# Four-layer network with window attention, pooling, Fourier, gated and full attention mixers

A Trainium2 kernel in raw Bass, and a series of changes to it. Each change is traced through the code, then its result is given.

The kernel keeps the activations transposed in `self.x`, with features on the 128 partitions, and runs two blocks of two layers whose mixers and feed-forward steps add into it. Large products go through `Stream`, which fetches weight tiles with `sync` DMAs, splits them into high and low parts, multiplies them on the tensor engine and hands the PSUM result to a `consume` function. In `window_attention` four query blocks of 128 tokens each score eight heads in the order `HEAD_ORDER`, apply a softmax with a maximum and a sink term, transpose the probabilities into `pt` and multiply them by `v`. Ordering is explicit: every counted instruction increments the semaphore of its counter (one per compute engine, others for DMAs) and returns a `Ticket`, and `Program.wait` makes an engine wait for the values of the tickets it is given, skipping `None` and values already waited for.

## The inputs

The reference program's inputs, by name, type and shape:

~~~text
x: float32 [1, 512, 1024]
c: float32 [1, 1024]
positions: int32 [1, 512]
ada_w: float32 [2, 1024, 6144]
ada_b: float32 [2, 6144]
ln_g: float32 [2, 2, 1024]
ln_b: float32 [2, 2, 1024]
ab_w_in: float32 [1, 1024, 2816]
ab_w_out: float32 [1, 1024, 1024]
hgrn_lb_raw: float32 [1, 512]
hgrn_norm_g: float32 [1, 128]
attn_sinks: float32 [1, 8]
pool_w: float32 [1, 4, 256, 256]
pool_scale: float32 [1, 1024]
ffn_w_up: float32 [2, 1024, 5632]
ffn_conv_w: float32 [2, 3, 2816]
ffn_conv_b: float32 [2, 2816]
ffn_w_down: float32 [2, 2816, 1024]
c_2: float32 [1, 1024]
ctx_2: float32 [1, 256, 1024]
c_ctx_2: float32 [1024]
w_mod_2: float32 [2, 1024, 6144]
b_mod_2: float32 [2, 6144]
g_norm_mix_2: float32 [2, 1024]
g_norm_ffn_2: float32 [2, 1024]
g_norm_final_2: float32 [1024]
w_even_in_2: float32 [1, 1024, 2064]
w_gla_gate_2: float32 [1, 2, 16, 256]
b_gla_gate_2: float32 [1, 2, 256]
g_gla_out_2: float32 [1, 512]
w_even_out_2: float32 [1, 1024, 1024]
w_qkv_2: float32 [1, 1024, 1536]
g_q_2: float32 [1, 128]
g_k_2: float32 [1, 128]
w_att_out_2: float32 [1, 1024, 1024]
w_ffn_up_2: float32 [2, 1024, 5632]
w_ffn_conv_2: float32 [2, 3, 5632]
b_ffn_conv_2: float32 [2, 5632]
w_ffn_down_2: float32 [2, 2816, 1024]
~~~

## The kernel

This version passes the check below. Parts that the changes do not touch are left out, as marked.

~~~python
from contextlib import ExitStack, contextmanager
import numpy as np
import concourse.bass as bass
from concourse import mybir
F32 = mybir.dt.float32
F32R = mybir.dt.float32r
I32 = mybir.dt.int32
U8 = mybir.dt.uint8
ALU = mybir.AluOpType
ACT = mybir.ActivationFunctionType
AX = mybir.AxisListType
P = 128
D = 1024
KD = D // P
CTX, LAT = 256, 512
TALL = CTX + LAT
CHUNK = 128
LEVELS = 7
F_FF = 2816
FT = F_FF // P
FG = FT // 2
NMOD = 6 * KD
BANK = 512
ALPHA = 4.0 ** 0.25
LN_EPS, RMS_EPS, EPS = 1e-5, 1e-6, 1e-6
NEG = -1.0e30
TWO_PI = 2.0 * np.pi
LATS = slice(CTX, TALL)
HEAD_ORDER = [0, 2, 4, 6, 1, 3, 5, 7]
class Ticket:
    def __init__(self, counter, value, loop):
        self.counter, self.value, self.loop = counter, value, loop
class Counter:
    def __init__(self, name, sem):
        self.name, self.sem, self.value = name, sem, 0
class Loop:
    def __init__(self, index, count, strides):
        self.index, self.count, self.strides, self.closed = index, count, strides, False
class Program:
    def __init__(self, nc, ctx):
# ... lines 41 to 43 left out
        for name in ("pe", "act", "dve", "pool", "w0", "w1", "m0", "m1", "load", "store", "early"):
            self.counters[name] = Counter(name, ctx.enter_context(nc.semaphore(f"done_{name}")))
    def wait(self, engine, *tickets):
        due = []
        for t in tickets:
            if t is None:
                continue
            value = t.value
            if t.loop is not None and t.loop.closed:
                value += (t.loop.count - 1) * t.loop.strides.get(t.counter.name, 0)
            inside = t.loop is not None and not t.loop.closed
            key = (engine, t.counter.name, inside)
            if self.waited.get(key, -1) >= value:
                continue
            self.waited[key] = value
            if inside:
                value = self.engines[engine].snap(value + t.loop.index * t.loop.strides.get(t.counter.name, 0))
            due.append((t.counter.sem, value))
        for sem, value in due:
            self.engines[engine].wait_ge(sem, value)
    def previous(self, t):
        return Ticket(t.counter, t.value - t.loop.strides[t.counter.name], t.loop)
    def done(self, name, instruction, step=1):
        c = self.counters[name]
        instruction.then_inc(c.sem, step)
        c.value += step
        return Ticket(c, c.value, self.loop)
    def at(self, name):
        return Ticket(self.counters[name], self.counters[name].value, self.loop)
    def pe(self, instruction):
        return self.done("pe", instruction)
    def act(self, instruction):
        return self.done("act", instruction)
    def dve(self, instruction):
        return self.done("dve", instruction)
    def pool(self, instruction):
        return self.done("pool", instruction)
    @contextmanager
# ... lines 82 to 92 left out
class Kernel:
    def __init__(self, nc, ctx, ins, out):
# ... lines 95 to 100 left out
        sb = lambda name, shape, dt=F32: ctx.enter_context(nc.sbuf_tensor(name, shape, dt))
        self.x = sb("x", [P, KD, TALL])
        self.h_hi = sb("h_hi", [P, KD, TALL], F32R)
        self.h_lo = sb("h_lo", [P, KD, TALL], F32R)
        self.w_raw = [sb(f"w_raw{i}", [P, FG * P]) for i in range(2)]
        self.w_hi = [sb(f"w_hi{i}", [P, FG * P], F32R) for i in range(2)]
# ... lines 107 to 112 left out
        self.mean = sb("mean", [P, LAT])
        self.rstd = sb("rstd", [P, TALL])
        self.gain = sb("gain", [P, 2, KD])
        self.tmp = [sb(f"tmp{i}", [P, LAT]) for i in range(2)]
        self.ps = ctx.enter_context(nc.psum_tensor("ps", [P, 8, BANK], F32))
        self.x_done = self.h_done = self.gain_read = self.bank_free = self.mods_made = None
        self.x_tile, self.sq_free, self.tmp_free = [None] * KD, [None, None], [None, None]
    def col(self, name, i=0, n=1):
        at = SMALL[name][0] + i
        return self.small[:, at:at + n]
    def load(self, dst, src, *after):
        p = self.p
        p.wait("sp", *after)
        return p.done("load", self.nc.sync.dma_start(dst, src), 16)
def _small_table():
    sizes = [("c1", 8), ("cc2", 8), ("c2", 8), ("ada_b", 96), ("mod_b", 96), ("ln_g", 32), ("ln_b", 32),
             ("lb_raw", 4), ("norm_g", 1), ("pool_scale", 8), ("fcw", 2 * 3 * FT), ("fcb", 2 * FT),
             ("gmix", 16), ("gffn", 16), ("gfin", 8), ("bgate", 4), ("ggla", 4), ("gq", 1), ("gk", 1),
             ("cw2", 2 * 3 * 2 * FT), ("cb2", 2 * 2 * FT), ("inv_freq", 1), ("sinks", 8)]
    table, at = {}, 0
    for name, n in sizes:
        table[name] = (at, n)
        at += n
    return table, at
SMALL, SMALL_COLS = _small_table()
def segments(tokens):
    both = [(0, CTX, 0), (CTX, LAT, 1)]
    return both if tokens == TALL else both[1:]
class Stream:
    def __init__(self, k, name, first, count, kt, hi, lo, tokens, token_major=False):
# ... lines 143 to 149 left out
    def fetch(self, n, where):
        k, p = self.k, self.k.p
        s = where
        tile = n if isinstance(n, int) else k.nc.sync.snap(n + self.first)
        p.wait("sp", k.free_w[s])
        cols = self.kt * P
        return p.done(f"w{s}", k.nc.sync.dma_start(k.w_raw[s][:, 0:cols], self.dram(tile)), 16)
    def split(self, s, loaded):
        k, p = self.k, self.k.p
        cols = self.kt * P
        raw, hi, lo = (t[s][:, 0:cols] for t in (k.w_raw, k.w_hi, k.w_lo))
        p.wait("act", loaded, k.free_hl[s])
        high = p.act(k.nc.scalar.activation(hi, raw, ACT.Copy))
        p.wait("dve", high)
# ... lines 164 to 166 left out
    def product(self, s, low, ps):
        k, p, nc = self.k, self.k.p, self.k.nc
        p.wait("pe", low, *k.free_ps[s], *self.ready)
        wh = k.w_hi[s][:, 0:self.kt * P].rearrange("p (k n) -> p k n", n=P)
        wl = k.w_lo[s][:, 0:self.kt * P].rearrange("p (k n) -> p k n", n=P)
# ... lines 172 to 189 left out
    def step(self, n, s, consume, has_next, has_fetch):
# ... lines 191 to 198 left out
        self.ready = ()
    def start(self, *ready):
        k = self.k
        self.ready = ready
# ... lines 203 to 234 left out
class Stages(Kernel):
    def constants(self):
        p, nc, ins = self.p, self.nc, self.ins
        self.load(self.small[:, :], ins["small"])
        self.load(self.ident[:, :], ins["ident"])
        self.load(self.x[:, :, LATS], ins["x"])
        self.consts = self.load(self.x[:, :, 0:CTX], ins["ctx"])
        self.ones_set = p.pool(nc.gpsimd.memset(self.ones[:, :], 1.0))
    def conditioning(self, ctx):
        p, nc = self.p, self.nc
        per = 4
        raw = [ctx.enter_context(nc.sbuf_tensor(f"m_raw{i}", [P, per, KD, P], F32)) for i in range(2)]
        c = ctx.enter_context(nc.sbuf_tensor("c_act", [P, 3, KD], F32))
# ... lines 248 to 251 left out
        for block, (name, ncol, c0) in enumerate((("ada_w", 1, 0), ("w_mod", 2, 1))):
# ... lines 253 to 257 left out
            def one(n, s):
                if not isinstance(n, int):
                    n = nc.sync.snap(n)
                p.wait("sp", state["read"][s])
                at = src[n, :, :] if isinstance(n, int) else src[bass.ds(n, 1), :, :].rearrange("o p c -> (o p) c")
                loaded = p.done(f"m{s}", nc.sync.dma_start(raw[s][:, :, :, :].rearrange("p f k n -> p (f k n)"), at), 16)
                p.wait("pe", loaded, state["freed"][s])
                for f in range(per):
                    for kk in range(KD):
# ... lines 267 to 303 left out
    def residual(self, block, layer, m, tokens, gate=None):
        x_ready = self.x_done
        def consume(n, s, ps, product):
            p, nc = self.p, self.nc
            p.wait("dve", product, x_ready if isinstance(n, int) else None)
            for t0, tn, bank in segments(tokens):
                g = self.mod(block, layer, m, n, seg=bank) if gate is None else gate(n)
                x = self.x[:, n if isinstance(n, int) else bass.ds(n, 1), t0:t0 + tn]
                if not isinstance(n, int):
                    x = x.rearrange("p o t -> p (o t)")
                done = p.dve(nc.vector.scalar_tensor_tensor(x, ps[:, bank, 0:tn], g, x, ALU.mult, ALU.add))
            self.x_done = done
            return (done,)
        return consume
    def column_sum(self, src, t0, tn, bank, square):
        p, nc = self.p, self.nc
        p.wait("pe", self.ones_set, self.bank_free)
        for f in range(KD):
            value = src[:, f, t0:t0 + tn]
            if square:
                p.wait("act", self.x_done, self.sq_free[f % 2], self.tmp_free[f % 2])
                squared = p.act(nc.scalar.activation(self.tmp[f % 2][:, 0:tn], value, ACT.Square))
                p.wait("pe", squared)
                value = self.tmp[f % 2][:, 0:tn]
            else:
                p.wait("pe", self.x_done)
            last = nc.tensor.matmul(self.ps[:, bank, 0:tn], self.ones[:, :], value, start=f == 0, stop=f == KD - 1)
            if square or f == KD - 1:
                last = p.pe(last)
                self.sq_free[f % 2] = last if square else self.sq_free[f % 2]
        return last
# ... lines 335 to 344 left out
    def layer_norm(self, which):
        p, nc = self.p, self.nc
        t0, tn = CTX, LAT
        mean = self.mean[:, 0:tn]
        summed = self.column_sum(self.x, t0, tn, 6, False)
        p.wait("dve", summed)
        p.wait("act", summed)
        made = self.bank_free = p.dve(nc.vector.tensor_scalar(mean, self.ps[:, 6, 0:tn], 1.0 / D, None, ALU.mult))
        for f in range(KD):
            x = self.x[:, f, t0:t0 + tn]
            p.wait("dve", made)
            self.x_done = p.dve(nc.vector.tensor_tensor(x, x, mean, ALU.subtract))
        summed = self.column_sum(self.x, t0, tn, 7, True)
        rstd = self.reciprocal_root(t0, tn, 7, summed, D, LN_EPS)
        for f in range(KD):
            x = self.x[:, f, t0:t0 + tn]
            p.wait("dve", rstd)
            scaled = p.dve(nc.vector.tensor_tensor(x, x, self.rstd[:, t0:t0 + tn], ALU.mult))
            p.wait("act", scaled)
            self.x_tile[f] = p.act(nc.scalar.activation(x, x, ACT.Identity, scale=self.col("ln_g", which * KD + f),
                                                        bias=self.col("ln_b", which * KD + f)))
        self.x_done = self.x_tile[KD - 1]
    def modulate1(self, layer, m, plain=None):
        p, nc = self.p, self.nc
        for f in range(KD):
            x = self.x[:, f, LATS]
            h = self.tmp[f % 2][:, 0:LAT] if plain is None else plain[:, f, :]
            p.wait("act", self.x_tile[f], self.mods_made, self.tmp_free[f % 2], self.sq_free[f % 2])
            made = p.act(nc.scalar.activation(h, x, ACT.Identity, scale=self.mod(0, layer, m + 1, f),
                                              bias=self.mod(0, layer, m, f)))
            if plain is None:
                self.h_done = self.tmp_free[f % 2] = self.split(f, CTX, LAT, h, made)
            else:
                self.h_done = made
            p.wait("pool", made)
            self.x_tile[f] = p.pool(nc.gpsimd.tensor_scalar(x, x, ALPHA, None, ALU.mult))
        self.x_done = self.x_tile[KD - 1]
    def rms_modulate(self, layer, m, gain, tokens):
        p, nc = self.p, self.nc
        for t0, tn, bank in segments(tokens):
            gains = self.gain[:, bank, :]
            p.wait("dve", self.mods_made, self.gain_read)
            gained = p.dve(nc.vector.tensor_tensor(gains, self.mods2[:, layer, (m + 1) * KD:(m + 2) * KD, bank],
                                                   self.col(gain, layer * KD, KD), ALU.mult))
            summed = self.column_sum(self.x, t0, tn, 6 + bank, True)
            rstd = self.reciprocal_root(t0, tn, 6 + bank, summed, D, EPS)
            for f in range(KD):
                x, h = self.x[:, f, t0:t0 + tn], self.tmp[f % 2][:, 0:tn]
                p.wait("dve", rstd, self.tmp_free[f % 2], self.sq_free[f % 2])
                scaled = p.dve(nc.vector.tensor_tensor(h, x, self.rstd[:, t0:t0 + tn], ALU.mult))
                p.wait("act", gained, scaled)
                made = p.act(nc.scalar.activation(h, h, ACT.Identity, scale=self.gain[:, bank, f:f + 1],
                                                  bias=self.mod(1, layer, m, f, seg=bank)))
                self.h_done = self.tmp_free[f % 2] = self.split(f, t0, tn, h, made)
        self.gain_read = made
    def ffn(self, block, layer, tokens):
        p, nc = self.p, self.nc
        with ExitStack() as ctx:
            sb = lambda name, shape, dt=F32: ctx.enter_context(nc.sbuf_tensor(f"{name}_{block}{layer}", shape, dt))
# ... lines 404 to 497 left out
    def keep_token_major(self, dst, tokens, n0=0):
        tiles = tokens // P
        def consume(n, s, ps, product):
            p, nc = self.p, self.nc
            p.wait("act", product, self.z_free)
            for b in range((tiles + 3) // 4):
                m = min(4, tiles - 4 * b)
                self.z_done = p.act(nc.scalar.activation(
                    dst[:, 4 * b:4 * b + m, (n0 + n) * P:(n0 + n + 1) * P],
                    ps[:, b, 0:m * P].rearrange("p (t f) -> p t f", f=P), ACT.Copy))
            return (self.z_done,)
        return consume
    def straight(self, name, first, count, kt, hi, lo, tokens, consume, token_major=False, **strides):
        st = Stream(self, name, first, count, kt, hi, lo, tokens, token_major)
        st.start(self.h_done)
        st.run(consume, **strides)
    def decayed_products(self, levels, att, masks, q, k, b, comb, width, heads_of, ready, backward, first_mask):
        p, nc = self.p, self.nc
        n_tok = width
# ... lines 517 to 541 left out
    def load_masks(self, masks, name, att, after):
# ... lines 543 to 545 left out
        loaded = self.load(wide, self.ins[name], after)
        p.wait("pool", loaded)
        packed = p.pool(nc.gpsimd.tensor_copy(masks[:, :, :], wide))
        p.wait("pool", packed)
        return packed, p.pool(nc.gpsimd.memset(att[:, :, :], 0.0))
    def products_to(self, att, pairs, units, made, mask):
# ... lines 552 to 568 left out
    def even_mixer1(self):
        p, nc, ins = self.p, self.nc, self.ins
        self.z_free = None
        NC = LAT // CHUNK
        with ExitStack() as ctx:
            sb = lambda name, shape, dt=F32: ctx.enter_context(nc.sbuf_tensor(name, shape, dt))
            z = sb("z1", [P, 16, LAT])
            zk = sb("zk1", [P, 1, LAT])
            v = sb("v1", [P, NC, 5 * P])
            self.straight("in1", 0, 16, KD, self.h_hi, self.h_lo, LAT, self.keep(z, LAT), act=2)
            self.straight("in1", 16, 1, KD, self.h_hi, self.h_lo, LAT, self.keep(zk, LAT))
            self.straight("in1", 17, 5, KD, self.h_hi, self.h_lo, LAT, self.keep_token_major(v, LAT), token_major=True)
            z_done = self.z_done
            self.hgrn(ins, z, v, z_done)
            self.window_attention(ins, z, zk, v, z_done)
            self.straight("out1", 0, KD, KD, self.h_hi, self.h_lo, LAT, self.residual(0, 0, 2, LAT), dve=2)
    def hgrn(self, ins, z, v, z_done):
        p, nc = self.p, self.nc
        H, NC = 4, LAT // CHUNK
        W = H * LAT
        with ExitStack() as ctx:
            sb = lambda name, shape, dt=F32: ctx.enter_context(nc.sbuf_tensor(name, shape, dt))
# ... lines 591 to 633 left out
            logs = p.act(nc.scalar.activation(f, f, ACT.Ln))
            p.wait("dve", logs, loaded)
            for h in range(H):
                at = slice(h * LAT, (h + 1) * LAT)
# ... lines 638 to 729 left out
    def window_attention(self, ins, z, zk, v, z_done):
        p, nc = self.p, self.nc
        NB, QT, NQ = LAT // P, 4, 8
        with ExitStack() as ctx:
            sb = lambda name, shape, dt=F32: ctx.enter_context(nc.sbuf_tensor(name, shape, dt))
# ... lines 735 to 739 left out
            mask = sb("wmask", [P, 2 * P])
            s = sb("scores1", [P, NQ, 2 * P])
            pt = sb("probs1t", [P, 2 * NQ, P])
            m, rs, es = sb("wm", [P, NQ]), sb("wrs", [P, NQ]), sb("wes", [P, NQ])
            o = sb("wo", [P, QT, LAT])
            self.load(rot[:, :, :], ins["rot1"], self.h_done)
            self.load(mask[:, :], ins["wmask"])
            loaded = self.load(pos_i[:, :], ins["positions"].to_broadcast([P, LAT]))
            p.wait("dve", loaded, self.h_done)
            made = p.dve(nc.vector.tensor_copy(ang[:, :], pos_i[:, :]))
            p.wait("dve", made)
            angles = p.dve(nc.vector.tensor_scalar(ang[:, :], ang[:, :], self.col("inv_freq"), None, ALU.mult))
            parts = [6.28125, 0.0019350051879882812, 3.0199159819e-07]
            for dst, quarter in ((sin, 0.0), (cos, 0.25)):
                p.wait("dve", angles)
                made = p.dve(nc.vector.tensor_scalar(turns[:, :], ang[:, :], float(1.0 / TWO_PI), quarter, ALU.mult, ALU.add))
                p.wait("dve", made)
                made = p.dve(nc.vector.tensor_scalar(turns[:, :], turns[:, :], 12582912.0, -12582912.0, ALU.add, ALU.add))
                src = ang
                for part in parts:
                    p.wait("dve", made)
                    made = p.dve(nc.vector.scalar_tensor_tensor(dst[:, :], turns[:, :], -part, src[:, :], ALU.mult, ALU.add))
                    src = dst
                p.wait("dve", made)
                made = p.dve(nc.vector.tensor_scalar(dst[:, :], dst[:, :], quarter * TWO_PI, 3.1415925, ALU.add, ALU.min))
                p.wait("dve", made)
                angles = made = p.dve(nc.vector.tensor_scalar(dst[:, :], dst[:, :], -3.1415925, None, ALU.max))
                p.wait("act", made)
                tables = p.act(nc.scalar.activation(dst[:, :], dst[:, :], ACT.Sin))
            rotated, roped = [], None
            for j in range(QT + 1):
                x = z[:, 12 + j, :] if j < QT else zk[:, 0, :]
                bank = 4 + j % 2
                p.wait("pe", loaded, z_done, rotated[j - 2] if j > 1 else self.h_done)
                got = p.pe(nc.tensor.matmul(self.ps[:, bank, :], rot[:, 0, :], x, start=True, stop=True))
                p.wait("dve", got, tables, roped)
                made = p.dve(nc.vector.tensor_tensor(turns[:, :], self.ps[:, bank, :], sin[:, :], ALU.mult))
                rotated.append(made)
                made2 = p.dve(nc.vector.tensor_tensor(x, x, cos[:, :], ALU.mult))
                p.wait("dve", made2, made)
                roped = p.dve(nc.vector.tensor_tensor(x, x, turns[:, :], ALU.add))
            for g in range(2):
                p.wait("pe", roped, *rotated)
                got = p.pe(nc.tensor.matmul(self.ps[:, 4 + g, :], rot[:, 1 + g, :], zk[:, 0, :], start=True, stop=True))
                p.wait("act", got)
                keys = p.act(nc.scalar.activation(kk[:, g, :], self.ps[:, 4 + g, :], ACT.Copy))
            free = keys
            order = HEAD_ORDER
            for n in range(NB):
                k0 = max(n - 1, 0) * P
                nk = (n + 1) * P - k0
                m0 = 2 * P - nk
                p.wait("pe", roped, free)
                for i, h in enumerate(order):
                    rows = slice((h % 2) * 64, (h % 2) * 64 + 64)
                    last = nc.tensor.matmul(self.ps[:, 4 + i // 2, (i % 2) * 256:(i % 2) * 256 + nk],
                                            z[rows, 12 + h // 2, n * P:(n + 1) * P], kk[rows, h // 4, k0:k0 + nk],
                                            start=True, stop=True)
                scored = p.pe(last)
                got = self.ps[:, 4:8, :].rearrange("p b (i k) -> p (b i) k", k=256)[:, :, 0:nk]
                sn = s[:, :, 0:nk]
                p.wait("dve", scored, free)
                made = p.dve(nc.vector.scalar_tensor_tensor(sn, got, 64 ** -0.5,
                             mask[:, m0:2 * P].unsqueeze(1).to_broadcast([P, NQ, nk]), ALU.mult, ALU.add))
                p.wait("dve", made)
                made = p.dve(nc.vector.tensor_reduce(m[:, :], sn, AX.X, ALU.max))
                p.wait("dve", made)
                made = p.dve(nc.vector.tensor_tensor(m[:, :], m[:, :], self.col("sinks", 0, NQ), ALU.max))
                p.wait("dve", made)
                p.dve(nc.vector.tensor_tensor(es[:, :], self.col("sinks", 0, NQ), m[:, :], ALU.subtract))
                made = p.dve(nc.vector.tensor_tensor(sn, sn, m[:, :].unsqueeze(2).to_broadcast([P, NQ, nk]), ALU.subtract))
                p.wait("act", made)
                p.act(nc.scalar.activation(es[:, :], es[:, :], ACT.Exp))
                made = p.act(nc.scalar.activation(sn, sn, ACT.Exp))
                p.wait("dve", made)
                made = p.dve(nc.vector.tensor_reduce(rs[:, :], sn, AX.X, ALU.add))
                p.wait("dve", made)
                made = p.dve(nc.vector.tensor_tensor(rs[:, :], rs[:, :], es[:, :], ALU.add))
                p.wait("dve", made)
                made = p.dve(nc.vector.reciprocal(rs[:, :], rs[:, :]))
                p.wait("dve", made)
                probs = p.dve(nc.vector.tensor_tensor(sn, sn, rs[:, :].unsqueeze(2).to_broadcast([P, NQ, nk]), ALU.mult))
                nkb = nk // P
                p.wait("pe", probs)
                for i in range(NQ):
                    for j in range(nkb):
                        u = i * nkb + j
                        last = nc.tensor.matmul(self.ps[:, 4 + u // 4, (u % 4) * P:(u % 4 + 1) * P], sn[:, i, j * P:(j + 1) * P],
                                                self.ident[:, :], is_transpose=True, start=True, stop=True)
                turned = p.pe(last)
                nu = NQ * nkb
                p.wait("act", turned)
                moved = p.act(nc.scalar.activation(pt[:, 0:nu, :],
                              self.ps[:, 4:4 + nu // 4, :].rearrange("p b (i t) -> p (b i) t", t=P), ACT.Copy))
                p.wait("pe", moved)
                for i, h in enumerate(order):
                    rows = slice((h % 2) * 64, (h % 2) * 64 + 64)
                    for j in range(nkb):
                        last = nc.tensor.matmul(self.ps[rows, 4, (h // 2) * P:(h // 2 + 1) * P],
                                                v[:, k0 // P + j, (h // 4) * 64:(h // 4) * 64 + 64], pt[:, i * nkb + j, :],
                                                start=j == 0, stop=j == nkb - 1)
                mixed = p.pe(last)
                p.wait("act", mixed)
                free = p.act(nc.scalar.activation(o[:, :, n * P:(n + 1) * P],
                                                  self.ps[:, 4, :].rearrange("p (i t) -> p i t", t=P), ACT.Copy))
            for f in range(QT):
                self.h_done = self.split(4 + f, CTX, LAT, o[:, f, :], free)
            self.att_free = [self.h_done, self.h_done]
    def pool_mixer(self, layer):
        p, nc, ins = self.p, self.nc, self.ins
        with ExitStack() as ctx:
            sb = lambda name, shape, dt=F32: ctx.enter_context(nc.sbuf_tensor(name, shape, dt))
            h, recip = sb("pool_h", [P, KD, LAT]), sb("pool_recip", [P, 4, LAT])
            gate, wins = sb("pool_gate", [P, KD]), [sb(f"pool_win{i}", [P, LAT]) for i in range(4)]
            loaded = self.load(recip[:, :, :], ins["recip"], self.x_done)
            self.modulate1(layer, 0, plain=h)
            p.wait("dve", self.mods_made)
            gated = p.dve(nc.vector.tensor_tensor(gate[:, :], self.mods1[:, layer, 2 * KD:3 * KD], self.col("pool_scale", 0, KD), ALU.mult))
            p.wait("dve", self.h_done, loaded)
            self.h_done = None
            for f in range(KD):
                src = h[:, f, :]
                made = None
                for d in range(f // 2 + 1):
                    w = 1 << d
                    dst = wins[d % 2 + 2 * (f % 2)][:, :]
                    p.wait("dve", made, self.tmp_free[f % 2])
                    p.dve(nc.vector.tensor_tensor(dst[:, w:], src[:, w:], src[:, 0:LAT - w], ALU.add))
                    made = p.dve(nc.vector.tensor_copy(dst[:, 0:w], src[:, 0:w]))
                    src = dst
                p.wait("dve", made)
                made = p.dve(nc.vector.tensor_tensor(src, src, recip[:, f // 2, :], ALU.mult))
                p.wait("dve", made)
                made = p.dve(nc.vector.tensor_tensor(src, src, h[:, f, :], ALU.subtract))
                self.h_done = self.tmp_free[f % 2] = self.split(f, CTX, LAT, src, made)
            for g in range(4):
                at = slice(2 * g, 2 * g + 2)
                self.straight("pool", 2 * g, 2, 2, self.h_hi[:, at, :], self.h_lo[:, at, :], LAT,
                              self.shifted(self.residual(0, layer, 2, LAT, gate=lambda n: gate[:, n:n + 1]), 2 * g))
    def shifted(self, consume, by):
        return lambda n, s, ps, product: consume(n + by, s, ps, product)
    def even_mixer2(self):
        p, nc, ins = self.p, self.nc, self.ins
        T = TALL
        with ExitStack() as ctx:
            sb = lambda name, shape, dt=F32: ctx.enter_context(nc.sbuf_tensor(name, shape, dt))
            z = sb("z2", [P, 9, T])
            v = sb("v2", [P, T // P, 4 * P])
            self.z_free = self.h_done
            self.straight("in2", 0, 9, KD, self.h_hi, self.h_lo, T, self.keep(z, T), act=4)
            self.straight("in2", 9, 4, KD, self.h_hi, self.h_lo, T, self.keep_token_major(v, T), token_major=True)
            with ExitStack() as inner:
                u = inner.enter_context(nc.sbuf_tensor("u2", [P, 4, T], F32))
                self.straight("in2", 13, 4, KD, self.h_hi, self.h_lo, T, self.keep(u, T))
                self.fourier(inner, u, self.z_done)
            self.gla(z, v)
            self.straight("out2", 0, KD, KD, self.h_hi, self.h_lo, T, self.residual(1, 0, 2, T), dve=4)
    def fourier(self, ctx, u, z_done):
        p, nc, ins = self.p, self.nc, self.ins
        sb = lambda name, shape, dt=F32: ctx.enter_context(nc.sbuf_tensor(name, shape, dt))
# ... lines 900 to 907 left out
        for g in range(4):
            p.wait("pe", loaded, z_done, done, self.att_free[0], self.att_free[1])
            for t in range(TALL // P):
                last = nc.tensor.matmul(self.ps[:, 4 + t // 2, (t % 2) * 256:(t % 2) * 256 + 256],
                                        u[:, g, t * P:(t + 1) * P], feat[:, :], start=True, stop=True)
            got = p.pe(last)
            p.wait("act", got, done)
            rows = p.act(nc.scalar.activation(a[:, :, :], self.ps[:, 4:7, :].rearrange("p b (i c) -> p (b i) c", c=2 * P), ACT.Copy))
            p.wait("pe", rows)
# ... lines 917 to 924 left out
            got = p.pe(last)
            p.wait("act", got, done)
            p.act(nc.scalar.activation(f[:, 0:CTX], self.ps[:, 4, 0:CTX], ACT.Copy))
            made = p.act(nc.scalar.activation(f[:, CTX:TALL], self.ps[:, 5, 0:LAT], ACT.Copy))
# ... lines 929 to 931 left out
    def gla(self, z, v):
        p, nc, ins = self.p, self.nc, self.ins
        T, H, NC = TALL, 4, TALL // CHUNK
        W = 2 * T
        with ExitStack() as ctx:
            sb = lambda name, shape, dt=F32: ctx.enter_context(nc.sbuf_tensor(name, shape, dt))
# ... lines 938 to 956 left out
            for d in range(2):
                p.wait("pe", loaded, free, self.h_done)
                for f in range(2):
                    for t0, tn, bank in segments(T):
# ... lines 961 to 980 left out
                made = p.dve(nc.vector.tensor_scalar(loga[:, :], loga[:, :], 1.0 / 16.0, None, ALU.mult))
                p.wait("dve", made, loaded)
                for f in range(2):
                    at = slice(f * T, (f + 1) * T)
# ... lines 985 to 1030 left out
            orders = [list(range(NC)), list(range(lat0 - 1, -1, -1)) + list(range(NC - 1, lat0 - 1, -1))]
            p.wait("pool", q_done)
            for d in range(2):
                for f in range(2):
# ... lines 1035 to 1083 left out
    def attention(self):
        p, nc, ins = self.p, self.nc, self.ins
        T, NH, NKV, NT = TALL, 8, 2, LAT // P
        NS = T // P
        with ExitStack() as ctx:
            sb = lambda name, shape, dt=F32: ctx.enter_context(nc.sbuf_tensor(name, shape, dt))
            q, k = sb("aq", [P, NH, LAT]), sb("ak", [P, NKV, T])
            v = sb("av", [P, NS, NKV * P])
            cos, sin, rot = sb("acos", [P, LAT]), sb("asin", [P, LAT]), sb("arot", [P, P])
            s, pt = sb("ascores", [P, 2, NT, T]), sb("aprobs", [P, NS, LAT])
            nm, rs = sb("anm", [P, 2 * NT]), sb("ars", [P, 2 * NT])
            turned = sb("aturn", [P, LAT])
            o = sb("ao", [P, 2, LAT])
            self.z_free = self.h_done
            self.load(cos[:, :], ins["cos2"], self.h_done)
            self.load(sin[:, :], ins["sin2"])
            loaded = self.load(rot[:, :], ins["rot2"])
            self.straight("qkv", 0, 8, KD, self.h_hi, self.h_lo, LAT, self.keep(q, LAT), act=2)
            self.straight("qkv", 8, 2, KD, self.h_hi, self.h_lo, T, self.keep(k, T), act=4)
            self.straight("qkv", 10, 2, KD, self.h_hi, self.h_lo, T, self.keep_token_major(v, T), token_major=True)
            z_done = self.z_done
            h_read = self.free_hl[1 - self.slot]
            roped = None
            for j in range(NKV + NH):
                x, gain = (k[:, j, :], self.col("gk")) if j < NKV else (q[:, j - NKV, :], self.col("gq"))
                parts = [(t0, tn) for t0, tn, _ in segments(T)] if j < NKV else [(0, LAT)]
                for t0, tn in parts:
                    xs = x[:, t0:t0 + tn]
                    rstd = self.head_norm(xs, j, 4 + j % 2, P, EPS, z_done, tn)
                    p.wait("dve", rstd)
                    normed = p.dve(nc.vector.scalar_tensor_tensor(xs, xs, gain, self.rstd[:, 0:tn], ALU.mult, ALU.mult))
                    self.rstd_free = normed
                    ready = normed
                    if tn == LAT:
                        p.wait("pe", normed, loaded, rs_free if j else None)
                        got = p.pe(nc.tensor.matmul(self.ps[:, 6, :], rot[:, :], xs, start=True, stop=True))
                        p.wait("dve", got, loaded, roped)
                        made = rs_free = p.dve(nc.vector.tensor_tensor(turned[:, :], self.ps[:, 6, :], sin[:, :], ALU.mult))
                        made2 = p.dve(nc.vector.tensor_tensor(xs, xs, cos[:, :], ALU.mult))
                        p.wait("dve", made, made2)
                        ready = roped = p.dve(nc.vector.tensor_tensor(xs, xs, turned[:, :], ALU.add))
            free_s, free_pt = [None, None], None
            free_bank = [ready, ready]
            free_t = [ready, ready]
            for h in range(NH):
                sl = h % 2
                for t in range(NT):
                    bank = 2 * (t % 2)
                    p.wait("pe", ready, free_bank[t % 2], *self.free_ps[t % 2])
                    for i in range(2):
                        last = nc.tensor.matmul(self.ps[:, bank + i, 0:T // 2], q[:, h, t * P:(t + 1) * P],
                                                k[:, h // 4, i * (T // 2):(i + 1) * (T // 2)], start=True, stop=True)
                    scored = p.pe(last)
# ... lines 1137 to 1150 left out
                for j in range(NS):
                    p.wait("pe", probs, free_t[j % 2])
                    for t in range(NT):
                        last = nc.tensor.matmul(self.ps[:, 4 + j % 2, t * P:(t + 1) * P], s[:, sl, t, j * P:(j + 1) * P],
                                                self.ident[:, :], is_transpose=True, start=True, stop=True)
                    got = p.pe(last)
                    if j % 2:
                        p.wait("dve", got, free_pt)
                        free_t[1] = p.dve(nc.vector.tensor_copy(pt[:, j, :], self.ps[:, 5, :]))
                    else:
                        p.wait("act", got, free_pt)
                        free_t[0] = p.act(nc.scalar.activation(pt[:, j, :], self.ps[:, 4, :], ACT.Copy))
                free_s[sl] = got
                p.wait("pe", free_t[0], free_t[1], free_o[sl] if h > 1 else None)
                for j in range(NS):
                    last = nc.tensor.matmul(self.ps[:, 6 + sl, :], v[:, j, (h // 4) * P:(h // 4 + 1) * P], pt[:, j, :],
                                            start=j == 0, stop=j == NS - 1)
                mixed = free_pt = p.pe(last)
                p.wait("act", mixed, free_o[sl] if h > 1 else None, h_read)
                if h == 0:
                    free_o = [None, None]
                copied = p.act(nc.scalar.activation(o[:, sl, :], self.ps[:, 6 + sl, :], ACT.Copy))
                free_o[sl] = self.h_done = self.split(h, CTX, LAT, o[:, sl, :], copied)
            self.att_free = [self.h_done, self.h_done]
            self.free_ps = [[self.h_done], [self.h_done]]
            self.straight("attout", 0, KD, KD, self.h_hi, self.h_lo, LAT, self.residual(1, 1, 2, LAT), dve=2)
    def final_norm(self):
        p, nc = self.p, self.nc
        summed = self.column_sum(self.x, CTX, LAT, 6, True)
        rstd = self.reciprocal_root(CTX, LAT, 6, summed, D, EPS)
        p.wait("dve", rstd)
        for f in range(KD):
            x = self.x[:, f, LATS]
            made = p.dve(nc.vector.scalar_tensor_tensor(x, x, self.col("gfin", f), self.rstd[:, LATS], ALU.mult, ALU.mult))
            p.wait("sp", made)
            stored = p.done("store", nc.sync.dma_start(self.out[:, f, :], x), 16)
        p.wait("sp", stored)
def build(nc, ins, out):
    with ExitStack() as ctx:
        k = Stages(nc, ctx, ins, out)
        k.att_free, k.rstd_free, k.z_free = [None, None], None, None
        k.constants()
        with ExitStack() as early:
            k.conditioning(early)
        k.x_tile = [k.consts] * KD
        k.x_done = k.consts
        k.modulate1(0, 0)
        k.even_mixer1()
        k.layer_norm(0)
        k.modulate1(0, 3)
        k.ffn(0, 0, LAT)
        k.layer_norm(1)
        k.pool_mixer(1)
        k.layer_norm(2)
        k.modulate1(1, 3)
        k.ffn(0, 1, LAT)
        k.layer_norm(3)
        k.rms_modulate(0, 0, "gmix", TALL)
        k.even_mixer2()
        k.rms_modulate(0, 3, "gffn", TALL)
        k.ffn(1, 0, TALL)
        k.rms_modulate(1, 0, "gmix", TALL)
        k.attention()
        k.rms_modulate(1, 3, "gffn", LAT)
        k.ffn(1, 1, LAT)
        k.final_norm()
def shape_constants():
    c = {"ident": np.eye(P, dtype=np.float32)}
    s, t = np.meshgrid(np.arange(P), np.arange(P), indexing="ij")
    def level_masks(first, second):
        return [((s >> (l + 1)) == (t >> (l + 1))) & (((s >> l) & 1) == first) & (((t >> l) & 1) == second)
                for l in range(LEVELS)]
    fwd, bwd = level_masks(0, 1), level_masks(1, 0)
    pack = lambda ms: np.ascontiguousarray(np.stack(ms, 1).astype(np.int32))
    c["masks1"], c["masks2"] = pack(fwd + [s == t]), pack(fwd + bwd + [s == t])
    for name, n in (("reset1", LAT), ("reset2", TALL)):
        c[name] = np.ascontiguousarray(np.broadcast_to((np.arange(n) % CHUNK != 0).astype(np.float32), (P, n)))
    rel = np.arange(P)[:, None] + P - np.arange(2 * P)[None, :]
    c["wmask"] = np.where((rel >= 0) & (rel < P), 0.0, NEG).astype(np.float32)
# ... lines 1230 to 1265 left out
def columns(a):
    return np.moveaxis(a.reshape(*a.shape[:-1], a.shape[-1] // P, P), -1, 0).reshape(P, -1)
def layout(inputs):
# ... lines 1269 to 1274 left out
    parts = {
        "c1": columns(g["c"][0]), "c2": columns(g["c_2"][0]), "cc2": columns(g["c_ctx_2"]),
        "ada_b": columns(g["ada_b"]), "mod_b": columns(g["b_mod_2"]), "ln_g": columns(g["ln_g"]), "ln_b": columns(g["ln_b"]),
        "lb_raw": columns(g["hgrn_lb_raw"]), "norm_g": columns(g["hgrn_norm_g"]), "pool_scale": columns(g["pool_scale"]),
        "fcw": columns(g["ffn_conv_w"]), "fcb": columns(g["ffn_conv_b"]), "gmix": columns(g["g_norm_mix_2"]),
        "gffn": columns(g["g_norm_ffn_2"]), "gfin": columns(g["g_norm_final_2"]), "bgate": columns(g["b_gla_gate_2"]),
        "ggla": columns(g["g_gla_out_2"]), "gq": columns(g["g_q_2"]), "gk": columns(g["g_k_2"]),
        "cw2": columns(g["w_ffn_conv_2"].reshape(2, 3, 2, F_FF).transpose(0, 2, 1, 3)),
        "cb2": columns(g["b_ffn_conv_2"]), "inv_freq": c["inv_freq"],
        "sinks": np.broadcast_to(g["attn_sinks"][:, HEAD_ORDER], (P, 8)),
    }
    a["small"] = np.concatenate([parts[n] for n in SMALL], 1)
    for name, w in (("ada_w", g["ada_w"]), ("w_mod", g["w_mod_2"])):
        t = np.concatenate([tiles(w[0]), tiles(w[1])])
        a[name] = t.reshape(-1, 4, P, D).transpose(0, 2, 1, 3).reshape(-1, P, 4 * D)
    w = g["ab_w_in"][0]
    a["in1"] = tiles(np.concatenate([w[:, 0:1024], w[:, 1536:2048], w[:, 2048:2816], w[:, 1024:1536]], 1))
    a["out1"] = tiles(g["ab_w_out"][0])
    a["pool"] = np.concatenate([tiles(g["pool_w"][0, i]) for i in range(4)])
    for name, up, down in (("0", g["ffn_w_up"], g["ffn_w_down"]), ("1", g["w_ffn_up_2"], g["w_ffn_down_2"])):
        for layer in range(2):
# ... lines 1296 to 1305 left out
    return {n: np.ascontiguousarray(v) for n, v in a.items()}
def kernel(**inputs):
    import concourse.bacc as bacc
    from concourse.bass_utils import run_bass_kernel_spmd
    nc = bacc.Bacc("TRN2", target_bir_lowering=False, num_devices=1)
    arrays = layout(inputs)
    ins = {n: nc.dram_tensor(f"in_{n}", v.shape, mybir.dt.from_np(v.dtype), kind="ExternalInput").ap()
           for n, v in arrays.items()}
    out = nc.dram_tensor("out_y", (P, KD, LAT), F32, kind="ExternalOutput").ap()
    build(nc, ins, out)
    r = run_bass_kernel_spmd(nc, [{f"in_{n}": v for n, v in arrays.items()}], core_ids=[0])
    return np.ascontiguousarray(r.results[0]["out_y"].transpose(2, 1, 0).reshape(1, LAT, D))
~~~

## The check

Each version is built for the chip and then run in the instruction-level simulator with its race detector on. The run must end, and the outputs must be finite and agree with the reference within bounds. A version can fail by a data race (a PSUM bank conflict among them), a semaphore race, a deadlock, NaN or inf, wrong values, a read of memory that it has not written, or a refusal by the build. The simulator fills memory that was never written with NaN and refuses most reads of bytes that still belong to an earlier tile.

## Change 1, to the kernel above

~~~diff
--- before.py
+++ after.py
@@ -832,7 +832,7 @@
                 moved = p.act(nc.scalar.activation(pt[:, 0:nu, :],
                               self.ps[:, 4:4 + nu // 4, :].rearrange("p b (i t) -> p (b i) t", t=P), ACT.Copy))
                 p.wait("pe", moved)
-                for i, h in enumerate(order):
+                for h in range(NQ):
                     rows = slice((h % 2) * 64, (h % 2) * 64 + 64)
                     for j in range(nkb):
                         last = nc.tensor.matmul(self.ps[rows, 4, (h // 2) * P:(h // 2 + 1) * P],
~~~

In `window_attention`, the loop of matmuls that multiplies `pt` by `v` now runs `for h in range(NQ)` instead of `for i, h in enumerate(order)`, with its body unchanged. Two things are to be checked: whether the value of `i` in `pt[:, i * nkb + j, :]` selects the probabilities of head `h`, and whether each accumulation group in bank 4 of `self.ps` is complete before another `start` clears its bits.

The body reads `pt[:, i * nkb + j, :]`, while the new header binds only `h`. The last statement before it that binds `i` is the transposing loop, `for i in range(NQ):` with `NQ` = 8, which leaves `i` at 7. At `n` = 0, `nkb` is 1 and every head reads slot 7. From `n` = 1 on, `nkb` is 2 and every head reads slots 14 and 15. `u = i * nkb + j` put position 7 of `sn` there, and `order[7]` is head 7. Heads 0 to 6 therefore multiply `v` by head 7's probabilities.

In bank 4 each `h` issues its `nkb` matmuls one after another, from `start=j == 0` to `stop=j == nkb - 1`, on 64 partitions. The Trainium skill's PSUM page says that a group's first matmul clears bits, not data, over the bank in the quadrants it writes. Every earlier group is already complete, so this place holds.

The copy into `o` thus carries seven wrong heads, and `out1` adds them into `self.x`.

Verdict: it gives wrong values.

Result: the version gave wrong values.

~~~text
output 0 (1, 512, 1024): relative error 1.819e-01 (under 2e-2 is asked for); farthest at (0, 182, 570): -3.75925874710083 for 2.284428119659424
~~~

## Change 2, to the kernel above

~~~diff
--- before.py
+++ after.py
@@ -766,13 +766,13 @@
                 angles = made = p.dve(nc.vector.tensor_scalar(dst[:, :], dst[:, :], -3.1415925, None, ALU.max))
                 p.wait("act", made)
                 tables = p.act(nc.scalar.activation(dst[:, :], dst[:, :], ACT.Sin))
-            rotated, roped = [], None
+            rotated = []
             for j in range(QT + 1):
                 x = z[:, 12 + j, :] if j < QT else zk[:, 0, :]
                 bank = 4 + j % 2
                 p.wait("pe", loaded, z_done, rotated[j - 2] if j > 1 else self.h_done)
                 got = p.pe(nc.tensor.matmul(self.ps[:, bank, :], rot[:, 0, :], x, start=True, stop=True))
-                p.wait("dve", got, tables, roped)
+                p.wait("dve", got, tables)
                 made = p.dve(nc.vector.tensor_tensor(turns[:, :], self.ps[:, bank, :], sin[:, :], ALU.mult))
                 rotated.append(made)
                 made2 = p.dve(nc.vector.tensor_tensor(x, x, cos[:, :], ALU.mult))
~~~

In the rotary loop of `window_attention`, `roped` is no longer initialised to `None`, and the wait before the multiplication by `sin` no longer includes it. Two things are to be checked: whether each write of `turns` is ordered after the preceding iteration's add that reads `turns`, and whether `roped` is bound to the last add wherever later code waits for it.

In each iteration the vector engine issues the multiplication that writes `turns`, the product `x` by `cos`, and then, after `p.wait("dve", made2, made)`, the add that reads `turns`. Call their values of `done_dve` at `j` = 0 a+1, a+2 and a+3; that wait covers a+2. At `j` = 1 the matmul waits for `loaded`, `z_done` and `self.h_done`, all already waited for at `j` = 0, and reads `z[:, 13, :]`, which the add of `z[:, 12, :]` does not touch. So `got` can come before a+3. The vector engine then waits for `got`, and its wait for `tables` is already met. The multiplication overwrites `turns` with nothing that covers the add's read at a+3. Queue order is no substitute: the Trainium skill's VectorE page calls the drain after an operation a gap between starts, not a fence for data.

`roped` is assigned in each of the `QT + 1` = 5 iterations and first read after them, in `p.wait("pe", roped, *rotated)`. It is then the last add, so this place holds.

The unordered overwrite of `turns` is a data race.

Verdict: it fails with a data race.

Result: the version failed with a data race.

~~~text
RaceCondition: Single-core race (core 0)
WRITE(turns) without proper synchronization with prior op READ(turns) which is DVE instruction #202, but this WRITE is only synchronized with DVE instructions through #201.
Prior Instruction I-2035 : DVE TensorTensor wait:S[done_dve]>=201 out=[dt.float32@z1_set+6144:[[8192, 128], [1, 512]]] in=[dt.float32@z1_set+6144:[[8192, 128], [1, 512]], dt.float32@turns_set:[[512, 128], [1, 512]]] op=AluOpType.add  update:S[done_dve]++1
Current Instruction I-2038 : DVE TensorTensor wait:S[done_pe]>=101 out=[dt.float32@turns_set:[[512, 128], [1, 512]]] in=[dt.float32@ps_set+2560:[[4096, 128], [1, 512]], dt.float32@sin1_set:[[512, 128], [1, 512]]] op=AluOpType.mult  update:S[done_dve]++1
~~~

## Change 3, to the kernel above

~~~diff
--- before.py
+++ after.py
@@ -1103,7 +1103,6 @@
             self.straight("qkv", 10, 2, KD, self.h_hi, self.h_lo, T, self.keep_token_major(v, T), token_major=True)
             z_done = self.z_done
             h_read = self.free_hl[1 - self.slot]
-            roped = None
             for j in range(NKV + NH):
                 x, gain = (k[:, j, :], self.col("gk")) if j < NKV else (q[:, j - NKV, :], self.col("gq"))
                 parts = [(t0, tn) for t0, tn, _ in segments(T)] if j < NKV else [(0, LAT)]
@@ -1117,7 +1116,7 @@
                     if tn == LAT:
                         p.wait("pe", normed, loaded, rs_free if j else None)
                         got = p.pe(nc.tensor.matmul(self.ps[:, 6, :], rot[:, :], xs, start=True, stop=True))
-                        p.wait("dve", got, loaded, roped)
+                        p.wait("dve", got, loaded)
                         made = rs_free = p.dve(nc.vector.tensor_tensor(turned[:, :], self.ps[:, 6, :], sin[:, :], ALU.mult))
                         made2 = p.dve(nc.vector.tensor_tensor(xs, xs, cos[:, :], ALU.mult))
                         p.wait("dve", made, made2)
~~~

In `attention`, the initialisation of `roped` is removed, and the `dve` wait before the multiplication into `turned` now names only `got` and `loaded`. Two things are to be checked: whether the remaining waits order each write of `turned` after the preceding add that reads it, and whether no remaining statement reads `roped` before it is assigned.

`turned` is written by the multiplication after `p.wait("dve", got, loaded)` and read by the add that ends the same iteration. Before the next write, the next iteration issues `normed` on the vector engine, behind that add. `p.wait("pe", normed, loaded, rs_free if j else None)` holds the matmul `got` until `done_dve` reaches the value of `normed`. That value is higher than the add's. The next vector instruction after `normed` is the multiplication, which itself waits for `got`, so no later increment can stand in for the add's. Add, `normed`, `got` and multiplication form one chain. Each of the ten passes with `tn == LAT` has its own `normed`, so every rewrite of `turned` is ordered.

`roped` now occurs in the loop only as a target, in `ready = roped = p.dve(...)`. At `j` = 0 the parts are 256 and 512 tokens long, and the second meets `tn == LAT`, so the name is bound in the first iteration. The score loop waits for `ready`, which is still the last add. No read precedes an assignment.

Verdict: it passes the check.

Result: the version passed the check.
